# A change to a kernel

A Trainium2 kernel in Tile. Each change is traced through the code before it is run; then its result is given, and at the end why.

## The inputs

From the reference program:

~~~python
D_MODEL = 1024
BATCH = 1
SEQ = 1024
DEPTH = 2
BLOCK = 128
A_WIDTH = D_MODEL // 2
A_HEAD_DIM = 64
A_HEADS = A_WIDTH // A_HEAD_DIM
A_KV_HEADS = A_HEADS // 4
WINDOW = 128
B_WIDTH = D_MODEL - A_WIDTH
SSM_GROUP = 16
SSM_GROUPS = B_WIDTH // SSM_GROUP
SSM_STATE = 64
DT_MIN = 0.001
DT_MAX = 0.1
C_WIDTH = D_MODEL
C_HEADS = A_HEADS
C_HEAD_DIM = C_WIDTH // C_HEADS
C_KV_HEADS = C_HEADS // 4
IDX_HEADS = 8
IDX_DIM = 64
TOPK_MAX = 256
NUM_BUCKETS = 32
REL_MAX_DIST = 1024
EPS = 1e-6
NEG_INF = -1e30
EVEN_SPLITS = (A_WIDTH, A_KV_HEADS * A_HEAD_DIM, A_KV_HEADS * A_HEAD_DIM, A_WIDTH, B_WIDTH, B_WIDTH)
ODD_SPLITS = (C_WIDTH, C_KV_HEADS * C_HEAD_DIM, C_KV_HEADS * C_HEAD_DIM, C_WIDTH,
              IDX_HEADS * IDX_DIM, IDX_DIM, IDX_HEADS)
N_EVEN = (DEPTH + 1) // 2
N_ODD = DEPTH // 2
kernel_name = 'hybrid_swa_s5_dsa_block'
~~~

The reference program's inputs, by name, type and shape:

~~~text
x: float32 [1, 1024, 1024]
rel_bias: float32 [32, 8]
norm_g: float32 [2, 1024]
ev_w_in: float32 [1, 1024, 2304]
ev_w_out: float32 [1, 1024, 1024]
ev_q_norm_g: float32 [1, 64]
ev_k_norm_g: float32 [1, 64]
ev_sinks: float32 [1, 8]
ev_ssm_log_dt: float32 [1, 32]
ev_ssm_a_re: float32 [1, 32, 64]
ev_ssm_a_im: float32 [1, 32, 64]
ev_ssm_b_re: float32 [1, 32, 64, 16]
ev_ssm_b_im: float32 [1, 32, 64, 16]
ev_ssm_c_re: float32 [1, 32, 16, 64]
ev_ssm_c_im: float32 [1, 32, 16, 64]
ev_ssm_d: float32 [1, 32, 16]
ev_glu_w: float32 [1, 512, 1024]
ev_glu_b: float32 [1, 1024]
od_w_in: float32 [1, 1024, 3144]
od_w_out: float32 [1, 1024, 1024]
od_q_norm_g: float32 [1, 128]
od_k_norm_g: float32 [1, 128]
~~~

## The kernel

This version passes the check below. Parts that the changes do not touch are left out, as marked.

~~~python
import math
from contextlib import ExitStack
import concourse.bass as bass
import concourse.tile as tile
from concourse import mybir
from concourse._compat import with_exitstack
F32 = mybir.dt.float32
F32R = mybir.dt.float32r
BF16 = mybir.dt.bfloat16
I32 = mybir.dt.int32
U16 = mybir.dt.uint16
AF = mybir.ActivationFunctionType
OP = mybir.AluOpType
AX = mybir.AxisListType
PSUM = bass.MemoryType.PSUM
DRAM = bass.MemoryType.DRAM
L = 1024
D = 1024
NT = 8
EPS = 1e-6
NEG = -1e30
TOPK = 256
# ... lines 23 to 35 stand in the diff
QB = 5.6
AHEAD = 1
FB = 2.6
XB = 5
XH = 10
SQ_G = 3
SKIP = 1
QL = 6.5
QA = 4.4
EARLYA = 0
EARLY = 2
LATE = 0.7
FZ = 1152
def bc(ap, shape):
    return ap.to_broadcast(shape)
def rd(ap):
    return ap.bitcast(F32)
@with_exitstack
def tile_hybrid_swa_s5_dsa(
    ctx: ExitStack, tc: tile.TileContext,
    xT_in, rbias, ng, w0, wg, wo0, w1, wki, wo1, q0g, k0g, q1g, k1g, sinks, ldt_in, sa_in, sb_in, sc_in, sd_in,
    glub_in, outT, dbg=None,
):
    nc = tc.nc
    V, S, G, T = nc.vector, nc.scalar, nc.gpsimd, nc.tensor
    GE, CE = V, V
    dma = nc.sync.dma_start
    dbg = dbg or {}
    def pool(name, bufs=1, **kw):
        return ctx.enter_context(tc.tile_pool(name=name, bufs=bufs, **kw))
    def bcast_rows(ap, n):
        return bass.AP(tensor=ap.tensor, offset=ap.offset, ap=[[0, 128], [1, n]])
    dr = pool("dr", space=DRAM)
    const = pool("const")
    ps_tr = pool("ps_tr", bufs=2, space=PSUM)
    es_mm = ExitStack()
    ps_mm = es_mm.enter_context(tc.tile_pool(name="ps_mm", bufs=3, space=PSUM, reuse_waits="tile"))
    es_w = ExitStack()
    wp = es_w.enter_context(tc.tile_pool(name="wp", bufs=2, reuse_waits="tile"))
    WMAX = 256
    ident = const.tile([128, 128], F32, name="ident")
    V.memset(ident, 1.0)
    G.affine_select(out=ident, in_=ident, pattern=[[1, 128]], compare_op=OP.is_equal, fill=0.0,
# ... lines 79 to 85 left out
    G.memset(ones, 1.0)
# ... lines 87 to 89 left out
    def head_gains(sp):
# ... lines 91 to 94 left out
        for c, n in ((slice(0, 64), 64), (slice(64, 192), 128)):
# ... lines 96 to 104 left out
    def load_w(src):
# ... lines 106 to 108 left out
        with tc.high_priority():
            raw = raw_pools[i % len(raw_pools)].tile([128, 8, WMAX], F32, name="wraw", bufs=1)
            for k in range(0, 8, 2 if i == 0 else 8):
                ks = slice(k, k + 2 if i == 0 else 8)
# ... lines 113 to 115 left out
        hi = wp.tile([128, 8, WMAX], F32R, name="whi")
        lo = wp.tile([128, 8, WMAX], F32R, name="wlo")
        eng = V if i in LO_ON_V else G
        def piece(k, n):
            p_ = (slice(None), slice(k, k + n), slice(0, width))
            S.copy(hi[p_], raw[p_])
            eng.tensor_sub(lo[p_], raw[p_], rd(hi[p_]))
        return (hi, lo), [piece, WSTEP if i in LO_ON_V else 8, 0]
    class Stream:
        def __init__(self, specs):
            self.specs, self.got, self.i, self.todo, self.lazy, self.after = specs, [], 0, [], False, ()
        def step(self, n=2):
            if self.todo:
                piece, _, k = self.todo[0]
                with behind(self.after):
                    piece(k, n)
                self.todo[0][2] += n
                if k + n == 8:
                    self.todo.pop(0)
        def flush(self):
            with tc.high_priority():
                while self.todo:
                    self.step(self.todo[0][1])
        def prefetch(self, n):
            while len(self.got) < n:
                self.flush()
                hl, todo = load_w(self.specs[len(self.got)])
                self.got.append(hl)
                self.todo.append(todo)
            if not self.lazy:
                self.flush()
        def get(self, n=1):
            r = []
            for _ in range(n):
                self.prefetch(min(self.i + 2, len(self.specs)))
                r.append(self.got[self.i])
                self.i += 1
            return r if n > 1 else r[0]
    last_rstd = [None]
    def rstd_of(pool_, ms, n, name):
        r = pool_.tile([128, 4], F32, name=name)[:, :n]
        G.tensor_scalar(r, ms, EPS, None, op0=OP.add)
        last_rstd[0] = G.tensor_tensor(r, r, neghalf[:, :n], op=OP.pow).ins
        return r
    def mean_square(acc, n, r):
        ps = ps_tr.tile([128, 8], F32, name="tr")[:, :n]
        for i in range(n):
            T.matmul(ps[:, i:i + 1], acc[:, i * 128:(i + 1) * 128], ones[:, 0:1], start=True, stop=True)
        V.tensor_scalar(r, ps, 1.0 / D, EPS, op0=OP.mult, op1=OP.add)
        G.tensor_tensor(r, r, neghalf[:, :n], op=OP.pow)
    def proj_rows(ps, hT, toks, w, c0, c1):
        hi, lo = w
        for k in range(8):
            a, b = hT[0][:, k, toks], hT[1][:, k, toks]
# ... lines 170 to 175 stand in the diff
            ts = slice(t0 + i, t0 + i + n)
            o = ps[:, i:i + n]
            for k in range(8):
                a, b = hi[:, k, c0:c0 + 128], lo[:, k, c0:c0 + 128]
# ... lines 180 to 185 stand in the diff
        ki = sp.tile([128, n], I32, name="exi", bufs=2)
        V.tensor_scalar(a, xin, 88.0, -87.0, op0=OP.min, op1=OP.max)
        V.tensor_scalar(kf, a, 1.0 / math.log(2.0), MAGIC, op0=OP.mult, op1=OP.add)
        V.tensor_scalar(kf, kf, MAGIC, None, op0=OP.subtract)
        V.scalar_tensor_tensor(a, kf, -0.693359375, a, op0=OP.mult, op1=OP.add)
        V.scalar_tensor_tensor(a, kf, 0.693359375 - math.log(2.0), a, op0=OP.mult, op1=OP.add)
        V.tensor_scalar(pl, a, 1.0 / 5040.0, None, op0=OP.mult)
        for d_ in (720.0, 120.0, 24.0, 6.0, 2.0, 1.0):
            V.scalar_tensor_tensor(pl, pl, 1.0 / d_, a, op0=OP.add, op1=OP.mult)
        V.tensor_scalar(ki, kf, 127.0, 8388608.0, op0=OP.add, op1=OP.mult)
        V.scalar_tensor_tensor(o, pl, 1.0, ki.bitcast(F32), op0=OP.add, op1=OP.mult)
    g1r_d = dr.tile([8, FZ], F32, name="g1r_d")
    g_d = dr.tile([8, 128, FZ], F32, name="g_d")
    qT_d = dr.tile([4, 128, L], F32, name="qT_d")
    ga_d = dr.tile([4, 128, L], F32, name="ga_d")
    gb_d = dr.tile([4, 128, L], F32, name="gb_d")
    att_d = dr.tile([4, 128, L], F32, name="att_d")
    y_d = dr.tile([4, 8, 16, 8, 128], F32, name="y_d")
    hT_d = dr.tile([D, L], F32, name="hT_d")
    r_d = dr.tile([8, 128], F32, name="r_d")
    u_d = dr.tile([4, 8, 16, 8, 128], F32, name="u_d")
    q1_d = dr.tile([8, 128, 8, 128], F32, name="q1_d")
    o1_d = dr.tile([4, 128, 8, 128], F32, name="o1_d")
    g1_d = dr.tile([8, 128, 8, 128], F32, name="g1_d")
    def skewed(h, z0, n):
        return bass.AP(tensor=g_d.tensor, offset=g_d.offset + h * 128 * FZ + z0, ap=[[FZ - 1, 128], [1, n]])
    wstream = Stream([w0[i] for i in range(9)] + [wg[i] for i in range(2)] + [wo0[i % 4] for i in range(8)]
                     + [w1[i] for i in (0, 1) + tuple(2 + "0123kvabcd".index(c) for c in PROJ1)] + [wo1[i % 4] for i in range(8)])
    es_stg = ExitStack()
    stg = es_stg.enter_context(tc.tile_pool(name="stg", bufs=2, reuse_waits="tile"))
    es_kv = ExitStack()
    kvp = es_kv.enter_context(tc.tile_pool(name="kv", bufs=1, side="right", reuse_waits="tile"))
    kT = kvp.tile([128, 3, L], F32R, name="kT")
    vt = kvp.tile([128, NT, 128], F32, name="vt")
    es_h0 = ExitStack()
    hp = es_h0.enter_context(tc.tile_pool(name="h0", bufs=1, reuse_waits="tile"))
    hT = (hp.tile([128, 8, L], F32R, name="hT_hi"), hp.tile([128, 8, L], F32R, name="hT_lo"))
# ... lines 223 to 227 left out
    ups = [ps_s5.tile([128, 512], F32, name="ps5") for _ in range(3)] + [ps_mm.tile([128, 512], F32, name="mm")]
    with tc.tile_pool(name="x0", bufs=1, reuse_waits="tile") as xp:
# ... lines 230 to 238 left out
        with tc.manual_schedule(engines={mybir.EngineType.SP}):
            xts.append(xp.tile([128, L], F32, name="xt", bufs=XB))
            wstream.prefetch(1)
            for k in range(1, XB):
                x_load(k)
        w = wstream.get()
        acc = xp.tile([128, L], F32, name="acc")
        for k in range(8):
# ... lines 247 to 251 left out
            for c in range(0, L, 512 if k == 0 else L):
                cs_ = slice(c, c + (512 if k == 0 else L))
                S.activation(hT[0][:, k, cs_], xt[:, cs_], AF.Copy, scale=gain[:, 0, k:k + 1])
                V.scalar_tensor_tensor(hT[1][:, k, cs_], xt[:, cs_], gain[:, 0, k:k + 1], rd(hT[0][:, k, cs_]),
                                       op0=OP.mult, op1=OP.subtract)
            if k:
                sq = xp.tile([128, L], F32, name="sq", bufs=2)
                S.activation(sq, xt, AF.Square)
                (G if k < SQ_G else V).tensor_add(acc, acc, sq)
            else:
                S.activation(acc, xt, AF.Square)
            for half in range(2):
                for f in range(2):
                    o, hs = ups[2 * f + half], slice(half * 512, half * 512 + 512)
# ... lines 266 to 275 left out
        dma(rb, bass.AP(tensor=r_d.tensor, offset=r_d.offset, ap=[[0, 128], [1, L]]))
        V.tensor_scalar(rr[:, 1], rr[:, 0], 0.125, None, op0=OP.mult)
    def norm_heads(ps, nh, dh, gain=None, t=None):
        st = stg.tile([128, 256], F32, name="st", bufs=4)[:, :nh * dh].rearrange("p (h d) -> p h d", h=nh)
        ms = stg.tile([128, 4], F32, name="nms", bufs=2)
        for h in range(nh):
            S.activation(st[:, h], ps[:, h * dh:(h + 1) * dh], AF.Square,
                         scale=dh ** -0.5 if t is None else rr[:, 1, t:t + 1], accum_out=ms[:, h:h + 1])
        r = rstd_of(stg, ms[:, :nh], nh, "nr")
        if t is not None:
            G.tensor_tensor(r, r, bc(rr[:, 0, t:t + 1], [128, nh]), op=OP.mult)
        for h in range(nh):
            S.activation(st[:, h], ps[:, h * dh:(h + 1) * dh], AF.Copy, scale=r[:, h:h + 1])
        if gain is not None:
            G.tensor_mul(st, st, bc(gain, [128, nh, dh]))
        return st
    def q_chunk(c):
        w = wstream.get()
        for i in range(NT):
            ps = ps_mm.tile([128, 512], F32, name="mm")
            proj_rows(ps[:, :256], hT, slice(i * 128, (i + 1) * 128), w, 0, 256)
# ... lines 297 to 300 left out
            qt = stg.tile([128, 512], F32, name="gst", bufs=2)[:, :256].rearrange("p (j t) -> p j t", j=2)
            S.copy(qt, pt[:, 0:2, :])
            dma(qT_d[2 * c:2 * c + 2, :, i * 128:(i + 1) * 128].rearrange("j p t -> p j t"), qt)
    def gate_chunk(dst, f0):
        w = wstream.get()
        for f in range(2):
            for half in range(2):
                ps = ps_mm.tile([128, 512], F32, name="mm")
                proj_cols(ps, hT, half * 512, w, f * 128, 256)
                st = stg.tile([128, 512], F32, name="gst", bufs=2)
                V.tensor_mul(st, ps, rb[:, half * 512:(half + 1) * 512])
                dma(dst[f0 + f, :, half * 512:(half + 1) * 512], st)
# ... lines 313 to 321 left out
    with tc.tile_pool(name="s5p", bufs=1, side="right", reuse_waits="tile") as sp:
# ... lines 323 to 341 left out
        V.tensor_scalar(k, ang, 1.0 / (2 * math.pi), MAGIC, op0=OP.mult, op1=OP.add)
        V.tensor_scalar(k, k, MAGIC, None, op0=OP.subtract)
# ... lines 344 to 346 left out
        V.scalar_tensor_tensor(r, k, -c1, ang, op0=OP.mult, op1=OP.add)
        V.scalar_tensor_tensor(r, k, -c2, r, op0=OP.mult, op1=OP.add)
        V.scalar_tensor_tensor(r, k, -c3, r, op0=OP.mult, op1=OP.add)
# ... lines 350 to 352 left out
        V.tensor_scalar(tt, tt, -1.0, math.pi / 2, op0=OP.mult, op1=OP.add)
# ... lines 354 to 360 left out
        V.tensor_scalar(nre, nre, -1.0, None, op0=OP.add)
# ... lines 362 to 370 left out
        G.memset(CB, 0.0)
# ... lines 372 to 396 left out
        def unit(e):
# ... lines 398 to 400 left out
            V.tensor_scalar(small(0), small(0), -0.5, 1.5, op0=OP.mult, op1=OP.add)
# ... lines 402 to 408 left out
        for lv in range(4):
            n = 1 << lv
            er, ei = (bc(ue[:, lv, i, :, None], [128, 16, n]) for i in range(2))
            ts = [t[:, :16 * n].rearrange("p (j n) -> p j n", n=n) for t in tm]
            V.tensor_mul(ts[0], T16[:, 0, :, 0:n], er)
            V.tensor_mul(ts[1], T16[:, 1, :, 0:n], ei)
            V.tensor_mul(ts[2], T16[:, 1, :, 0:n], er)
            V.tensor_mul(ts[3], T16[:, 0, :, 0:n], ei)
            V.tensor_sub(T16[:, 0, :, n:2 * n], ts[0], ts[1])
            V.tensor_add(T16[:, 1, :, n:2 * n], ts[2], ts[3])
# ... lines 419 to 430 left out
    def u_chunk(cc):
        w = cc and wstream.get()
        for f in range(2):
            q = 2 * cc + f
            uT = s5.tile([128, 8, 128], F32, name="uT", bufs=2)
            for half in range(2):
                hs = slice(half * 512, half * 512 + 512)
                if cc:
                    ps = ps_mm.tile([128, 512], F32, name="mm")
# ... lines 440 to 449 left out
    w = wstream.get()
    for i in range(NT):
        ps = ps_mm.tile([128, 512], F32, name="mm")
        proj_rows(ps[:, :256], hT, slice(i * 128, (i + 1) * 128), w, 0, 256)
        S.activation(vt[:, i], ps[:, 128:256], AF.Copy, scale=rr[:, 0, i:i + 1])
# ... lines 455 to 458 left out
        if i % 4 == 3:
            ts = slice((i - 3) * 128, (i + 1) * 128)
            for kv in range(2):
                hs = slice(kv * 64, kv * 64 + 64)
                S.copy(kT[hs, kv, ts], pt[hs])
                V.tensor_sub(kT[hs, 2, ts], pt[hs], rd(kT[hs, kv, ts]))
                S.copy(kT[64 - kv * 64:128 - kv * 64, kv, ts], pt[hs])
    with tc.tile_pool(name="bias0", bufs=1, side="right", reuse_waits="tile") as bp:
# ... lines 467 to 477 left out
    G.memset(M, 0.0)
    X = s5q.tile([128, 4, 2, 129], F32, name="X")
    G.memset(X[:, :, :, 0:1], 0.0)
    def s5_quarter(qi):
        js = slice(4 * qi, 4 * qi + 4)
# ... lines 483 to 486 left out
        def cmul(eng, o, a, b_re, b_im, n, neg=False):
            b2 = [128, 2, 4, n]
            t, u = ((tmpg if eng is G else tmp)()[:, :8 * n].rearrange("p (t j n) -> p t j n", t=2, j=4)
                    for _ in range(2))
# ... lines 491 to 501 left out
        for lv, n in enumerate((1, 2, 4)):
# ... lines 503 to 506 left out
        cmul(G, W[:, :, :, 0, :], CT[:, :, js], pw[:, 0, 0, js, None], pw[:, 0, 1, js, None], 16, neg=True)
        for lv, n in enumerate((1, 2, 4)):
            for a0 in range(0, n, 2):
                m = min(2, n)
                cmul(G, Wf[:, :, :, 16 * (n + a0):16 * (n + a0 + m)], Wf[:, :, :, 16 * a0:16 * (a0 + m)],
# ... lines 512 to 546 left out
        for part, pp in enumerate((pr, pi)):
# ... lines 548 to 552 left out
        t1, t2, t3, t4 = (tmp() for _ in range(4))
# ... lines 554 to 560 left out
        for y_, t_ in ((yr, t1), (yi, t3)):
            for j in range(4):
                V.tensor_tensor_scan(v4(y_)[:, j], bc(R8[:, 4 * qi + j:4 * qi + j + 1], [128, 128]), v4(t_)[:, j],
                                     0.0, op0=OP.mult, op1=OP.add)
        V.tensor_mul(v4(t1), v4(yr), Tb[:, 0])
        V.tensor_mul(v4(t3), v4(yi), Tb[:, 1])
        for g2 in range(2):
            gs = slice(g2 * 64, g2 * 64 + 64)
# ... lines 569 to 571 left out
        for g2 in range(2):
            gs = slice(g2 * 64, g2 * 64 + 64)
# ... lines 574 to 588 left out
        dma(g_d[h], bass.AP(tensor=g1r_d.tensor, offset=g1r_d.offset + h * FZ, ap=[[0, 128], [1, FZ]]))
# ... lines 590 to 611 left out
    G.affine_select(out=bm, in_=bm, pattern=[[0, 8], [-1, 256]], compare_op=OP.is_ge, fill=NEG,
                    base=128, channel_multiplier=1)
    G.affine_select(out=bm, in_=bm, pattern=[[0, 8], [1, 256]], compare_op=OP.is_ge, fill=NEG,
                    base=-1, channel_multiplier=-1)
    def swa_q(b):
# ... lines 617 to 621 left out
        for kv in range(2):
            q_ = (slice(64 - kv * 64, 128 - kv * 64), slice(4 * kv, 4 * kv + 4))
            V.tensor_sub(qT[q_], qr[q_], rd(qT[q_]))
        return qT
    def swa_scores(b, kv, qT):
# ... lines 627 to 630 left out
        hs = slice(4 * kv, 4 * kv + 4)
        lo_rows = slice(kv * 64, kv * 64 + 64)
        for g in range(4):
# ... lines 634 to 639 left out
            V.tensor_tensor_reduce(s[:, g, :w], o, bm[:, h, 256 - w:], 1.0, -3e38, OP.add, OP.max, mx[:, g:g + 1])
# ... lines 641 to 647 left out
        if kv:
            G.tensor_mul(s[:, :, :w], s[:, :, :w], bc(den[:, :, None], [128, 4, w]))
# ... lines 650 to 694 left out
    with tc.high_priority():
        for half in range(2):
            hs = slice(half * 512, half * 512 + 512)
# ... lines 698 to 702 left out
    wstream.after = (yi.ins,)
# ... lines 704 to 711 left out
    for half in range(2):
        ca = tuple(cps[1 - half].tile([128, 8, 512], F32R, name=f"cat_{n}") for n in ("hi", "lo"))
# ... lines 714 to 719 left out
    for i in range(2):
        whi, wlo = wstream.get()
        wstream.after = ()
        for half in range(2):
            t0 = half * 512
            ca = cat[half]
            for n2 in range(2):
                n = 2 * i + n2
                pp = []
                for part in (1, 0):
                    ps = ps_mm.tile([128, 512], F32, name="mm")
# ... lines 731 to 743 left out
                G.tensor_mul(gt_, gt_, sg)
                V.scalar_tensor_tensor(sg, pp[1], glub[:, n:n + 1], gt_, op0=OP.add, op1=OP.mult)
                S.copy(ca[0][:, 4 + n], sg)
                V.tensor_sub(ca[1][:, 4 + n], sg, rd(ca[0][:, 4 + n]))
    for half in range(2):
        for g in range(4):
# ... lines 750 to 755 left out
            G.tensor_mul(at, at, sb)
# ... lines 757 to 761 left out
    hp1 = es_h1.enter_context(tc.tile_pool(name="h1", bufs=1, reuse_waits="tile"))
    h1T = (hp1.tile([128, 8, L], F32R, name="h1T_hi"), hp1.tile([128, 8, L], F32R, name="h1T_lo"))
    xp1 = es_c.enter_context(tc.tile_pool(name="x1", bufs=1, reuse_waits="tile"))
    for half in range(2):
        hs = slice(half * 512, half * 512 + 512)
# ... lines 767 to 772 left out
        for f in range(8):
            if f % 2 == 0:
                w = wstream.get()
            ps = ps_mm.tile([128, 512], F32, name="mm")
# ... lines 777 to 779 left out
            if f:
                sq = xp1.tile([128, 512], F32, name="sq1", bufs=2)
                S.activation(sq, xs[f], AF.Square)
                (V if f == 7 else G).tensor_add(acc, acc, sq)
# ... lines 784 to 789 left out
        ps = ps_tr.tile([128, 512], F32, name="tr")
        T.matmul(ps, ones, dg.rearrange("p i t -> p (i t)"), start=True, stop=True)
        rb1 = xp1.tile([128, 512], F32, name="acc1", bufs=2)
        S.copy(rb1, ps)
        for f in range(8):
            V.scalar_tensor_tensor(xs[f], xs[f], gain[:, 1, f:f + 1], rb1, op0=OP.mult, op1=OP.mult)
            S.copy(h1T[0][:, f, hs], xs[f])
            (V if f % 2 else G).tensor_sub(h1T[1][:, f, hs], xs[f], rd(h1T[0][:, f, hs]))
        if half == 0:
            es_c0.close()
            raw_pools.append(es_c.enter_context(tc.tile_pool(name="wp2", bufs=1, side="right", reuse_waits="tile")))
    ki_raw = []
    for k in range(0, 8, 3):
        n = min(3, 8 - k)
        t_ = stg.tile([128, 256], F32, name="st", bufs=4)[:, :n * 72].rearrange("p (k c) -> p k c", k=n)
        dma(t_, wki[:, k:k + n])
        ki_raw.append((slice(k, k + n), t_))
    wstream.prefetch(21)
    raw_pools.pop()
    es_c.close()
    es_m = ExitStack()
    mp = es_m.enter_context(tc.tile_pool(name="masks", bufs=1, side="right", reuse_waits="tile"))
    es_sc = ExitStack()
    tk = es_sc.enter_context(tc.tile_pool(name="sc", bufs=1, reuse_waits="tile"))
    es_i = ExitStack()
    ip = es_i.enter_context(tc.tile_pool(name="idx", bufs=1, side="right", reuse_waits="tile"))
    es_px = ExitStack()
    ps_x = es_px.enter_context(tc.tile_pool(name="ps_i", bufs=3, space=PSUM, reuse_waits="tile"))
    kiT = ip.tile([128, 2, L], F32R, name="kiT")
    for n, t_ in (("sg", BF16), ("lw", U16)):
        tk.tile([128, L], t_, name=n)
    sc = {b: tk.tile([128, 128 * (b + 1)], F32, name=f"sc{b}") for b in (7, 6, 5, 4, 3, 2)}
    qiT = [ip.tile([128, 8, n], F32R, name=f"qiT{n}") for n in (256, 512)]
    wstream.lazy = True
    w = [ip.tile([128, 8, 72], F32R, name=f"wki_{n}") for n in ("hi", "lo")]
    for ks, t_ in ki_raw:
        S.copy(w[0][:, ks], t_)
        G.tensor_sub(w[1][:, ks], t_, rd(w[0][:, ks]))
# ... lines 828 to 833 stand in the diff
        for k in range(8):
            a, b = w[0][:, k, :72], w[1][:, k, :72]
            T.matmul(ps[:72], a, h1T[0][:, k, hs], start=(k == 0), stop=False)
            T.matmul(ps[:72], a, h1T[1][:, k, hs], start=False, stop=False)
            T.matmul(ps[:72], b, h1T[0][:, k, hs], start=False, stop=(k == 7))
        S.copy(kiT[:64, 0, hs], ps[:64])
        V.tensor_sub(kiT[:64, 1, hs], ps[:64], rd(kiT[:64, 0, hs]))
        S.copy(kiT[64:, 0, hs], ps[:64])
        S.copy(kiT[64:, 1, hs], rd(kiT[:64, 1, hs]))
        S.copy(wiT[:, hs], ps[64:72])
        pt = ps_tr.tile([128, 4, 8], F32, name="tr")
        for i in range(4):
            T.transpose(pt[:, i], wiT[:, half * 512 + i * 128:half * 512 + (i + 1) * 128], ident[:8, :8])
        V.tensor_scalar(wi[:, 4 * half:4 * half + 4], pt, 8.0 ** -0.5, 0.125, op0=OP.mult, op1=OP.mult)
    last_qi = [None]
    def index_queries(half):
        t0, n = (512, 512) if half else (256, 256)
        for f in range(4):
            ps = ps_mm.tile([128, 512], F32, name="mm")
            proj_cols(ps, h1T, t0, (wa, wb)[f // 2], (f % 2) * 128, n, n)
            for u in range(2):
                up, dn = slice(u * 64, u * 64 + 64), slice(64 - u * 64, 128 - u * 64)
                last_qi[0] = S.copy(qiT[half][up, 2 * f + u], ps[up, :n]).ins
# ... lines 857 to 869 stand in the diff
        nch = 1 if w <= 512 else 2
        n = w // nch
        for c in range(nch):
            o = sc[b][:, c * n:(c + 1) * n]
            for h in range(8):
                ps = ps_x.tile([128, 512], F32, name="psi")
                T.matmul(ps[:, :n], qT[:, h, :], kiT[:, 0, c * n:(c + 1) * n], start=True, stop=False)
                up = slice(h % 2 * 64, h % 2 * 64 + 64)
                T.matmul(ps[:, :n], qT[up, h, :], kiT[up, 1, c * n:(c + 1) * n], start=False, stop=True)
                r = ip.tile([128, 512], F32, name="relu", bufs=3)
                S.activation(r[:, :n], ps[:, :n], AF.Relu)
# ... lines 881 to 893 stand in the diff
    kT = tuple(akv.tile([128, 2, L], F32R, name=f"k1T_{n}") for n in ("hi", "lo"))
    vh = tuple(akv.tile([128, NT, 256], F32R, name=f"v1_{n}") for n in ("hi", "lo"))
    def head_rows(to):
        w = wstream.get()
        for i in range(NT):
            ps = ps_two[i % 2].tile([128, 512], F32, name="mm")
            proj_rows(ps[:, :256], h1T, slice(i * 128, (i + 1) * 128), w, 0, 256)
            wstream.step()
            to(i, ps)
    def to_k(i, ps):
        st = norm_heads(ps, 2, 128, gk1)
        pt = ps_tr.tile([128, 4, 128], F32, name="tr")
        for kv in range(2):
            T.transpose(pt[:, kv, :], st[:, kv], ident)
        hi = kT[0][:, :, i * 128:(i + 1) * 128]
        S.copy(hi, pt[:, 0:2, :])
        V.tensor_sub(kT[1][:, :, i * 128:(i + 1) * 128], pt[:, 0:2, :], rd(hi))
    def to_v(i, ps):
        S.copy(vh[0][:, i], ps[:, :256])
        V.tensor_sub(vh[1][:, i], ps[:, :256], rd(vh[0][:, i]))
    def to_q(c):
        def f(i, ps):
            st = norm_heads(ps, 2, 128)
            pt = ps_tr.tile([128, 4, 128], F32, name="tr")
            for j in range(2):
                T.transpose(pt[:, j, :], st[:, j], ident)
            qt = stg.tile([128, 512], F32, name="gst", bufs=2)[:, :256].rearrange("p (j t) -> p j t", j=2)
# ... lines 921 to 931 stand in the diff
            for half in range(2):
                ps = ps_two[half].tile([128, 512], F32, name="mm")
                proj_cols(ps, h1T, half * 512, w, f * 128)
                wstream.step(4)
# ... lines 936 to 942 stand in the diff
            ps_two = (ps_mm, es_pm.enter_context(tc.tile_pool(name="ps_m1", bufs=3, space=PSUM, reuse_waits="tile")))
        if c in "abcd":
            gate_chunk1("abcd".index(c))
        else:
            head_rows(to_k if c == "k" else to_v if c == "v" else to_q(int(c)))
    wstream.lazy = False
    wstream.flush()
    es_pm.close()
    ones_b = const.tile([128, 1], BF16, name="ones_b")
    V.memset(ones_b, 1.0)
    mk = {}
    sh = {}
    for b in range(2, NT):
        sh[b] = tk.tile([128, 128 * (b + 1)], BF16, name=f"sh{b}")
        S.copy(sh[b], sc[b].bitcast(BF16).rearrange("p (n u) -> p n u", u=2)[:, :, 1])
    cnts = {p: tk.tile([128, 32, len(p)], F32, name=f"cnt{p[0]}") for p in PAIRS}
    def count(blocks, it, thr):
        cnt = cnts[blocks][:, it]
        for j, b in enumerate(blocks):
            junk = tk.tile([128, 128 * (blocks[-1] + 1)], BF16, name=f"junk{blocks[0]}")
            V.tensor_scalar(junk[:, :128 * (b + 1)], sh[b] if it < 16 else sh[b].bitcast(U16),
                            thr if isinstance(thr, float) else thr[:, j:j + 1],
                            None, op0=OP.is_ge, op1=OP.add, accum_out=cnt[:, j:j + 1])
        y = tk.tile([128, len(blocks)], I32 if it < 16 else F32, name=f"y{blocks[0]}{it // 16}", bufs=2)
        V.tensor_scalar(y, cnt, TOPK - 0.5, -1.0 if it == 0 else float(1 << (31 - it)) * (1 if it < 16 else -1),
                        op0=OP.is_lt, op1=OP.mult)
        return y
    def search_high(blocks, it, thr):
        y = count(blocks, it, 0.0 if it == 0 else thr.bitcast(F32))
        new = tk.tile([128, len(blocks)], I32, name=f"thr{blocks[0]}", bufs=3)
        if it == 0:
            V.tensor_single_scalar(new, y, 1 << 30, op=OP.bitwise_xor)
        elif it < 15:
            V.scalar_tensor_tensor(new, y, 1 << (30 - it), thr, op0=OP.bitwise_xor, op1=OP.bitwise_xor)
        else:
            V.tensor_tensor(new, y, thr, op=OP.bitwise_xor)
        return new
    def low_halves(blocks, th):
# ... lines 981 to 986 left out
        for j, b in enumerate(blocks):
# ... lines 988 to 994 left out
    def search_low(blocks, it, thr):
# ... lines 996 to 998 left out
        if it == 16:
            V.tensor_scalar(new, y, 49152.0, None, op0=OP.add)
        elif it < 31:
            V.scalar_tensor_tensor(new, y, float(1 << (30 - it)), thr, op0=OP.add, op1=OP.add)
# ... lines 1003 to 1005 left out
    def tie_mask(blocks, th, lt):
        nb = len(blocks)
        v = tk.tile([128, nb], I32, name=f"v{blocks[0]}")
        V.tensor_tensor(v, th, lt, op=OP.bitwise_xor)
# ... lines 1010 to 1013 left out
        V.tensor_scalar(need, need, -1.0, float(TOPK), op0=OP.mult, op1=OP.add)
        for j, b in enumerate(blocks):
# ... lines 1016 to 1021 left out
            V.tensor_tensor_scan(sc[b], bc(ones_b, [128, w]), e_, 0.0, op0=OP.mult, op1=OP.add)
            V.scalar_tensor_tensor(e_, sc[b], need[:, j:j + 1], e_, op0=OP.is_gt, op1=OP.mult)
            mk[b] = mp.tile([128, w], BF16, name=f"mk{b}")
            V.scalar_tensor_tensor(mk[b], e_, NEG, lt_, op0=OP.mult, op1=OP.add)
# ... lines 1026 to 1040 left out
    G.memset(mk0, 0.0)
    G.affine_select(out=mk0, in_=mk0, pattern=[[-1, 128]], compare_op=OP.is_ge, fill=NEG,
# ... lines 1043 to 1047 left out
    def dsa_q(pool_, qr):
        qT = tuple(pool_.tile([128, 4, 128], F32R, name=f"q1T_{n}", bufs=2) for n in ("hi", "lo"))
# ... lines 1050 to 1056 left out
    def dsa_scores(pool_, s_tile, b, kv, qT, ss):
# ... lines 1058 to 1061 left out
        for g in range(4):
# ... lines 1063 to 1065 left out
            for i, c0 in enumerate(range(0, w, n)):
                o = ps_q.tile([128, 512], F32, name="pq")[:, :n]
                ks = slice(c0, c0 + n)
                bt = akv.tile([128, 512], F32, name="bt", bufs=6)[:, :n]
                last_ttr[1] = dma(bt, skewed(h, 1023 - 128 * b + c0, n)).ins
                with behind(last_rstd):
                    if b < 2:
                        G.tensor_add(bt[:, w - 128:], bt[:, w - 128:], mk0)
                    else:
                        G.tensor_add(bt, bt, mk[b][:, ks])
# ... lines 1076 to 1078 left out
                ttr = V.tensor_tensor_reduce(s[:, ks], o, bt, -1.0, 3e38 if i == 0 else mn[:, g:g + 1],
                                       OP.add, OP.min, mn[:, 4 * i + g:4 * i + g + 1])
                last_ttr[0] = ttr.ins
                last = c0 + n == w
                if last:
                    nm = mn[:, 4 * i + g:4 * i + g + 1]
                    S.activation(s, s, AF.Exp, scale=-1.0, bias=nm, accum_out=den[:, g:g + 1])
                    V.reciprocal(den[:, g:g + 1], den[:, g:g + 1])
                    if NORM_ON[g] == "P":
                        G.tensor_mul(s, s, bc(den[:, g:g + 1], [128, w]))
                    elif NORM_ON[g] == "V":
                        V.tensor_scalar(s, s, den[:, g:g + 1], None, op0=OP.mult)
                    else:
                        S.activation(s, s, AF.Copy, scale=den[:, g:g + 1])
                yield
    def pieces(b):
        return 4 if b < 4 else 8
    def dsa_tr(pool_, ss, t):
# ... lines 1097 to 1099 left out
        pT = tuple(pool_.tile([128, 512], F32R, name=f"pT1_{n}", bufs=2) for n in ("hi", "lo"))
# ... lines 1101 to 1104 left out
    def dsa_out(pool_, b, kv, ss, pT, po, between):
        vs = slice(kv * 128, (kv + 1) * 128)
# ... lines 1107 to 1114 left out
    class Filler:
        def __init__(self, gen):
            self.gen, self.owed = gen, 0.0
        def __call__(self, us):
            self.owed += us
            while self.owed > 0:
                got = next(self.gen, None)
                if got is None:
                    break
                self.owed -= got
    def run_units(units, pool_of, s_tile_of, finish, quota, first, hooks):
# ... lines 1126 to 1128 left out
                if i not in raw:
                    raw[i] = dsa_q_load(*units[i])
                if pool_of(i) and i not in qs:
                    qs[i] = dsa_q(pool_of(i), raw[i])
        def start(i):
            queries(i)
            ss = []
            ready.append(ss)
            return dsa_scores(pool_of(i), s_tile_of(i), *units[i], qs[i], ss)
        queries(0)
        queries(1)
        for _ in start(0):
            pass
        fill(first)
        pT = dsa_tr(pool_of(0), ready[0], 0)
        for i, (b, kv) in enumerate(units):
            hooks.get(i, lambda: None)()
            po = ps_mm.tile([128, 512], F32, name="mm")
            n = i + 1
            last = n == len(units)
            gen, todo = (iter(()), 0) if last else (start(n), pieces(units[n][0]))
            queries(i + 2)
            steps = max(1, b - (EARLYA if i < 8 else EARLY))
            done = [0]
            q = quota(i)
            def between(t):
                want = min(todo, -(-todo * (t + 1) // steps))
                while done[0] < want:
                    next(gen, None)
                    done[0] += 1
                    if i not in (8, 15) or t >= SKIP:
                        fill((1.0 - LATE) * q / todo)
                if i not in (8, 15) or t >= SKIP:
                    fill((LATE if todo else 1.0) * q / (b + 1))
                if t == b and not last:
                    for _ in gen:
                        pass
# ... lines 1166 to 1191 stand in the diff
    ps_two = (ps_mm, ps_mm)
    def finish_a(b, kv, po):
        ao = stg.tile([128, 512], F32, name="gst", bufs=2).rearrange("p (g k) -> p g k", g=4)
        dma(ao, g1_d[b, :, 4 * kv:4 * kv + 4])
        V.scalar_tensor_tensor(ao, po.rearrange("p (g k) -> p g k", g=4), 0.5, ao, op0=OP.mult, op1=OP.mult)
        dma(o1_d[b, :, 4 * kv:4 * kv + 4], ao)
    def attn_T():
        return tuple(ap_[0].tile([128, 8, 512], F32R, name=f"aT_{n}", bufs=1) for n in ("hi", "lo"))
    def gated(o, gv):
        V.scalar_tensor_tensor(gv, o, 0.5, gv, op0=OP.mult, op1=OP.mult)
    def to_aT(b, kv, gv, aT):
        qc = slice((b % 4) * 128, (b % 4 + 1) * 128)
        S.copy(aT[0][:, 4 * kv:4 * kv + 4, qc], gv)
        V.tensor_sub(aT[1][:, 4 * kv:4 * kv + 4, qc], gv, rd(aT[0][:, 4 * kv:4 * kv + 4, qc]))
    def out_pieces(half, aT, ahead=None):
        if half:
            order = [(0, 0), (1, 0), (0, 1), (1, 1), (2, 0), (2, 1), (3, 0), (3, 1)]
        else:
            order = [(c, th) for c in range(4) for th in range(2)]
        ws = {}
        for i, (c, th) in enumerate(order):
            if c not in ws:
                ws[c] = wstream.get()
            hi, lo = ws[c]
            for f2 in range(2):
                if ahead and i < 2:
                    ahead(2 * i + f2)
                toks = slice(th * 256, th * 256 + 256)
                rows = slice(c * 256 + f2 * 128, c * 256 + f2 * 128 + 128)
                ts = slice(half * 512 + th * 256, half * 512 + th * 256 + 256)
                hr = stg.tile([128, 256], F32, name="st", bufs=4)
                dma(hr, hT_d[rows, ts])
                ps = ps_mm.tile([128, 512], F32, name="mm")[:, :256]
                for k in range(8):
                    a, b = hi[:, k, f2 * 128:f2 * 128 + 128], lo[:, k, f2 * 128:f2 * 128 + 128]
                    T.matmul(ps, a, aT[0][:, k, toks], start=(k == 0), stop=False)
                    T.matmul(ps, a, aT[1][:, k, toks], start=False, stop=False)
                    T.matmul(ps, b, aT[0][:, k, toks], start=False, stop=(k == 7))
                    if k == 3:
                        if not half or i > 2:
                            with paced():
                                wstream.step()
                        yield 1.3
                V.tensor_add(hr, ps, hr)
                dma(outT[rows, ts], hr)
# ... lines 1237 to 1243 stand in the diff
        if i <= 8:
            p, w = fp, 512 if i % 2 else 640
        else:
            p, w = ap_[0] if i % 2 else tp[0], L
        return lambda: p.tile([128, w], F32, name=f"s1_{i % 2}", bufs=4)
    def finish(i, b, kv, po):
        if b < 4:
            finish_a(b, kv, po)
            return
        if i == 8:
            es_f.close()
            tp.append(es_a.enter_context(tc.tile_pool(name="att_r", bufs=1, side="right", reuse_waits="tile")))
        with tc.issue_after(last_ttr[1]):
            gv = tp[0].tile([128, 4, 128], F32, name="gat1", bufs=8)
            dma(gv, g1_d[b, :, 4 * kv:4 * kv + 4])
        gated(po.rearrange("p (g k) -> p g k", g=4), gv)
        kept.append((b, kv, gv))
        if len(kept) == GB:
            fill(100.0)
            aT = attn_T()
            def convert(t):
                with paced():
                    for k_ in kept[2 * t:min(2 * t + 2, GB)]:
                        to_aT(*k_, aT)
            convert(0)
            kept.append(aT)
            fill.gen, fill.owed = out_pieces(1, aT, lambda t: convert(t + 1)), 0.0
        elif len(kept) > GB:
            to_aT(b, kv, gv, kept[GB])
    def first_half():
        fill(100.0)
        es_h1.close()
        ap_.append(es_a.enter_context(tc.tile_pool(name="att_l", bufs=1, reuse_waits="tile")))
        aT = attn_T()
        with tc.issue_after(last_ttr[0]), tc.issue_after(last_ttr[1]):
            for b in range(4):
# ... lines 1280 to 1283 left out
        fill.gen, fill.owed = out_pieces(0, aT), 0.0
    wstream.lazy = True
    with tc.manual_schedule(engines={mybir.EngineType.PE}):
        run_units(units, pool_of, s_tile_of, finish, lambda i: QA if i < 8 else QB if i < 15 else QL, 5.2, {8: first_half})
        fill(100.0)
# ... lines 1289 to 1295 left out
def _lay(inputs):
    import numpy as _np
    a = {k: _np.asarray(v) for k, v in inputs.items()}
    def chunks(w, width=256):
# ... lines 1300 to 1308 left out
    o = {
        'xT': a['x'][0].T, 'rbias': a['rel_bias'].T, 'ng': a['norm_g'].reshape(2, 8, 128).transpose(2, 0, 1),
        'w0': chunks(_np.concatenate([u[:, :256], w[:, 512:768], u[:, 256:], w[:, :512], ga, w[:, 1792:]], axis=1)),
        'wg': a['ev_glu_w'][0].reshape(4, 8, 16, 1024).swapaxes(1, 2).reshape(4, 128, 2, 2, 256).transpose(3, 1, 0, 2, 4).reshape(2, 128, 8, 256),
        'wo0': chunks(wo),
        'w1': chunks(_np.concatenate([w1[:, 2560:3072], w1[:, :2560]], axis=1)),
        'wki': chunks(w1[:, 3072:], 72)[0], 'wo1': chunks(a['od_w_out'][0]),
# ... lines 1316 to 1323 left out
def kernel(**inputs):
# ... lines 1325 to 1327 left out
    from concourse import mybir as _mybir
    from concourse.bass_utils import run_bass_kernel_spmd as _run
# ... lines 1330 to 1341 left out
~~~

## The check

Each version is built for the chip and then run in the instruction-level simulator with its race detector on. The run must end, and the outputs must be finite and agree with the reference within bounds. A version can fail by a data race, a semaphore race, a deadlock, NaN or inf, wrong values, a read of memory that it has not written, or a refusal by the build. The simulator fills memory that was never written with NaN and refuses most reads of bytes that still belong to an earlier tile. Tile gives a tile its slot at its first write; tiles of one tag take their slots in the order in which the code first writes them, while other ready work may be reordered; a deadlock over slots is found when the kernel is built. The race detector takes semaphore waits and drains, with what follows from them, as order. Queue order serves between TensorE's matmuls and transposes, except in the row-tile case below; on another engine it does not order a compute instruction's write after an earlier compute instruction's read, whatever the distance. It also counts as data races, when nothing orders them, two engines on one PSUM bank and 32-partition quadrant, reads included; two matmuls from different row tiles of one tiling mode into one bank and quadrant; and two Pool instructions in which different Q7 cores both read or both write the same 16 partitions, the cores being counted from each operand's start partition. A wait on an engine's compute instruction covers its earlier compute instructions. Most reads of SBUF or PSUM bytes last written under another tensor's name are refused, padding included.

## Change 1, to the kernel above

~~~diff
--- before.py
+++ after.py
@@ -23,13 +23,14 @@
 BUCKET_LO = [0, 1, 2, 3, 4, 5, 6, 7, 8, 9, 10, 11, 12, 13, 14, 15, 16, 21, 27, 35, 46, 59, 77, 99,
              128, 166, 216, 280, 363, 470, 609, 790]
 SWA_AHEAD = 4
-GATES_BEFORE = 2
-PROJ1 = "01kv23abcd"
+PROJ1 = "a01kv23bcd"
 PX_UNTIL = 4
 WI_F = 3
 PAIRS = ((2, 3), (4, 5), (6, 7))
-SC_ORDER = (2, 3, 4, 5, 6, 7)
-SC_ON_G = []
+SC_A = 1.0
+SC_B = 1.0
+SC_C = 1.0
+SC_D = 0.0
 GB = 7
 NORM_ON = "AAVV"
 WSTEP = 2
@@ -170,6 +171,7 @@
             T.matmul(ps, a, hi[:, k, c0:c1], start=(k == 0), stop=False)
             T.matmul(ps, a, lo[:, k, c0:c1], start=False, stop=False)
             T.matmul(ps, b, hi[:, k, c0:c1], start=False, stop=(k == 7))
+    tick = [None]
     def proj_cols(ps, hT, t0, w, c0, n=512, m=512):
         hi, lo = w
         for i in range(0, m, n):
@@ -180,6 +182,8 @@
                 T.matmul(o, a, hT[0][:, k, ts], start=(k == 0), stop=False)
                 T.matmul(o, a, hT[1][:, k, ts], start=False, stop=False)
                 T.matmul(o, b, hT[0][:, k, ts], start=False, stop=(k == 7))
+                if tick[0]:
+                    tick[0](n * 1.26e-3)
     MAGIC = 12582912.0
     def exp_of(sp, o, xin, n):
         a, kf, pl = (sp.tile([128, n], F32, name=f"ex{i}", bufs=2) for i in range(3))
@@ -828,6 +832,34 @@
     wa, wb = wstream.get(2)
     wiT = ip.tile([8, L], F32, name="wiT")
     wi = ip.tile([128, NT, 8], F32, name="wi")
+    def gate1_store(f, half, ps):
+        st = stg.tile([128, 512], F32, name="gst", bufs=2)
+        S.activation(st, ps, AF.Tanh, scale=0.5)
+        V.scalar_tensor_tensor(st, st, 1.0, ps, op0=OP.add, op1=OP.mult)
+        dma(g1_d[half * 4:half * 4 + 4, :, f].rearrange("b p t -> p b t"), st.rearrange("p (b t) -> p b t", b=4))
+    def gate_pieces(chunks, step=None):
+        ws = [wstream.get() for _ in chunks]
+        for half in range(2):
+            for c, (hi, lo) in zip(chunks, ws):
+                for f in range(2):
+                    ps = ps_mm.tile([128, 512], F32, name="mm")
+                    for i in range(0, 512, 256):
+                        ts = slice(half * 512 + i, half * 512 + i + 256)
+                        o = ps[:, i:i + 256]
+                        for k in range(8):
+                            a, b = hi[:, k, f * 128:f * 128 + 128], lo[:, k, f * 128:f * 128 + 128]
+                            T.matmul(o, a, h1T[0][:, k, ts], start=(k == 0), stop=False)
+                            T.matmul(o, a, h1T[1][:, k, ts], start=False, stop=False)
+                            T.matmul(o, b, h1T[0][:, k, ts], start=False, stop=(k == 7))
+                            if step:
+                                yield 0.325
+                            elif k % 4 == 3 and k + i < 256:
+                                yield 1.3
+                    gate1_store(2 * c + f, half, ps)
+                    if step:
+                        step(2)
+                    else:
+                        yield 1.3
     def index_keys(half):
         ps = ps_mm.tile([128, 512], F32, name="mm")
         hs = slice(half * 512, half * 512 + 512)
@@ -857,13 +889,6 @@
                 if half and f == WI_F and not u:
                     wstream.after = (last_qi[0],)
                 V.tensor_sub(qiT[half][dn, 2 * f + u], ps[up, :n], rd(qiT[half][up, 2 * f + u]))
-    index_keys(0)
-    index_queries(0)
-    index_keys(1)
-    index_queries(1)
-    wstream.flush()
-    wstream.after = ()
-    wstream.lazy = False
     def index_scores(b):
         qT = qiT[b // 4][:, :, (b % 4 - (0 if b // 4 else 2)) * 128:][:, :, :128]
         w = 128 * (b + 1)
@@ -881,13 +906,42 @@
                 if h == 0:
                     V.tensor_scalar(o, r[:, :n], wi[:, b, 0:1], None, op0=OP.mult)
                 else:
-                    (G if (b, c) in SC_ON_G else V).scalar_tensor_tensor(o, r[:, :n], wi[:, b, h:h + 1], o, op0=OP.mult, op1=OP.add)
+                    V.scalar_tensor_tensor(o, r[:, :n], wi[:, b, h:h + 1], o, op0=OP.mult, op1=OP.add)
+                yield n
         dg = sc[b][:, w - 128:w]
         G.affine_select(out=dg, in_=dg, pattern=[[-1, 128]], compare_op=OP.is_ge, fill=NEG,
                         base=0, channel_multiplier=1)
-    with tc.high_priority():
-        for b in SC_ORDER:
-            index_scores(b)
+    def all_scores():
+        for b in range(2, NT):
+            yield from index_scores(b)
+    todo, owed = all_scores(), [0.0]
+    def beside(us):
+        owed[0] += us
+        with tc.high_priority():
+            while owed[0] > 0:
+                n = next(todo, None)
+                if n is None:
+                    owed[0] = -1e9
+                else:
+                    owed[0] -= SC_A * (n / 960 + 0.06)
+    with tc.manual_schedule(engines={mybir.EngineType.PE}):
+        index_keys(0)
+        index_queries(0)
+        tick[0] = beside
+        owed[0] = -SC_B
+        index_keys(1)
+        index_queries(1)
+        wstream.flush()
+        wstream.after = ()
+        wstream.lazy = True
+        gates = gate_pieces((0,), wstream.step)
+        owed[0] += SC_D
+        while owed[0] > -1e8:
+            got = next(gates, None)
+            beside(100.0 if got is None else got / SC_C)
+        for _ in gates:
+            pass
+        tick[0] = None
     es_i.close()
     es_a = ExitStack()
     akv = es_a.enter_context(tc.tile_pool(name="akv", bufs=1, side="right", reuse_waits="tile"))
@@ -921,11 +975,6 @@
             S.copy(qt, pt[:, 0:2, :])
             dma(q1_d[i, :, 2 * c:2 * c + 2], qt)
         return f
-    def gate1_store(f, half, ps):
-        st = stg.tile([128, 512], F32, name="gst", bufs=2)
-        S.activation(st, ps, AF.Tanh, scale=0.5)
-        V.scalar_tensor_tensor(st, st, 1.0, ps, op0=OP.add, op1=OP.mult)
-        dma(g1_d[half * 4:half * 4 + 4, :, f].rearrange("b p t -> p b t"), st.rearrange("p (b t) -> p b t", b=4))
     def gate_chunk1(c):
         w = wstream.get()
         for f in range(2):
@@ -936,7 +985,9 @@
                 gate1_store(2 * c + f, half, ps)
     ps_two = (ps_mm, ps_mm)
     wstream.lazy = True
-    for i, c in enumerate(PROJ1[:GATES_BEFORE - 4]):
+    for i, c in enumerate(PROJ1):
+        if not i or c in "cd":
+            continue
         if i == PX_UNTIL:
             es_px.close()
             es_pm = ExitStack()
@@ -1166,26 +1217,6 @@
                     return dsa_tr(pool_of(n), ready[0], 0)
             pT = dsa_out(pool_of(i), b, kv, ready.pop(0), pT, po, between)
             finish(i, b, kv, po)
-    def gate_pieces(chunks):
-        ws = [wstream.get() for _ in chunks]
-        for half in range(2):
-            for c, (hi, lo) in zip(chunks, ws):
-                for f in range(2):
-                    ps = ps_mm.tile([128, 512], F32, name="mm")
-                    for i in range(0, 512, 256):
-                        ts = slice(half * 512 + i, half * 512 + i + 256)
-                        o = ps[:, i:i + 256]
-                        for k in range(8):
-                            a, b = hi[:, k, f * 128:f * 128 + 128], lo[:, k, f * 128:f * 128 + 128]
-                            T.matmul(o, a, h1T[0][:, k, ts], start=(k == 0), stop=False)
-                            T.matmul(o, a, h1T[1][:, k, ts], start=False, stop=False)
-                            T.matmul(o, b, h1T[0][:, k, ts], start=False, stop=(k == 7))
-                            if k == 3:
-                                yield 1.3
-                        if i == 0:
-                            yield 1.3
-                    gate1_store(2 * c + f, half, ps)
-                    yield 1.3
     es_f = ExitStack()
     fp = es_f.enter_context(tc.tile_pool(name="att_a", bufs=1, side="right", reuse_waits="tile"))
     ps_q = es_a.enter_context(tc.tile_pool(name="ps_q", bufs=3, space=PSUM, reuse_waits="tile"))
@@ -1237,7 +1268,7 @@
                 yield 1.3
     units = [(b, kv) for kv in range(2) for b in range(4)] + [(b, kv) for b in range(4, NT) for kv in range(2)]
     ap_, tp, kept = [], [], []
-    fill = Filler(gate_pieces(range(GATES_BEFORE, 4)))
+    fill = Filler(gate_pieces((2, 3)))
     def pool_of(i):
         return fp if i <= 8 else ap_ and ap_[0]
     def s_tile_of(i):
~~~

### Trace

Step 1, the diff in order.
- Constants: `GATES_BEFORE`, `SC_ORDER` and `SC_ON_G` go; `PROJ1` becomes `"a01kv23bcd"`; `SC_A`, `SC_B`, `SC_C` are 1.0 and `SC_D` is 0.0. The spec list of `wstream` follows `PROJ1`.
- `tick = [None]` is added, and `proj_cols` calls `tick[0](n * 1.26e-3)` inside its k loop.
- `gate1_store` and `gate_pieces` move up. They touch tag `gst`, tag `mm` and `g1_d`; `step` is new.
- The straight sequence of `index_keys` and `index_queries` is removed from its old place.
- `index_scores` becomes a generator with `yield n` per head, and its accumulation is always on V.
- `all_scores`, `beside` and a PE `manual_schedule` block interleave scores with projections. Buffers are `qiT`, `kiT`, `wi`, `sc`, tag `psi` (3 slots) and tag `relu` (3 slots).
- The projection loop skips entry 0 and `c`, `d`; the filler takes `gate_pieces((2, 3))`.

Step 2, the weight order. The specs before w1 number 9 + 2 + 8 = 19, so `prefetch(21)` covers w1 chunks 0 and 1 at indices 19 and 20. Index 21 is now `a`, then `0,1,k,v,2,3,b,c,d` at 22 to 30. The consumers are `wstream.get(2)` for 19 and 20, `gate_pieces((0,), ...)` for 21, and the loop, which takes `0 1 k v 2 3 b` at 22 to 28. `gate_pieces((2, 3))` then takes 29 and 30. Every chunk meets its own user, and `"abcd".index("b")` gives 1. This agrees.

Step 3, the stepping of chunk 22. `get()` for index 21 calls `prefetch(23)`, which loads spec 22 and leaves its pieces in `todo`, since `lazy` is True. `gate_pieces` calls `step(2)` once per (half, f), four times, which is k = 0, 2, 4, 6; at `k + n == 8` the entry is popped. The two `whi` slots rotate 19, 20, 21, 22, so 22 takes the slot of `wb`, whose last matmuls are in `index_queries(1)`, emitted earlier. Nothing remains open here.

Step 4, the closing of `es_px`. `PX_UNTIL` is 4, and `PROJ1[4]` is now `v`; the pool `ps_i` closes there. Its users are the score matmuls, all emitted before `es_i.close()`, provided `todo` is drained. The driving loop runs until `owed[0]` is -1e9, which is set only when `next(todo, None)` returns None, and each exhausted gate adds 100.0. It therefore drains.

Step 5, the source operands of a score unit. `index_scores(b)` reads `qT[:, h, :]` with `qT = qiT[b // 4][:, :, ...]`. For b = 2 and 3 this is `qiT[0]`, written by `index_queries(0)`, which is emitted in full before `tick[0] = beside`. The key columns 0:384 and 0:512 and `wi[:, 2]`, `wi[:, 3]` come from `index_keys(0)`. These are complete.

For b = 4 and up, `b // 4` is 1, so the source is `qiT[1]`, written by `index_queries(1)`: `S.copy(qiT[half][up, 2 * f + u], ps[up, :n])` and `V.tensor_sub(qiT[half][dn, 2 * f + u], ...)`. Head h is written only by pass f = h // 2, after the `proj_cols` of that pass returns. The question is whether a b = 4 unit can be emitted while its f is still ahead.

Step 6, the budget run by hand. `owed[0] = -SC_B` is -1.0. `index_keys(1)` has its own matmuls and no tick. `index_queries(1)` calls `proj_cols` with n = m = 512, so each f makes one trip over i and eight ticks of 512 * 1.26e-3 = 0.64512. Ticks 1–8 belong to f = 0, 9–16 to f = 1, 17–24 to f = 2 and 25–32 to f = 3. `beside` emits a unit while the balance is above zero, then deducts `n / 960 + 0.06`.

- b = 2: w = 384, one chunk, n = 384, 0.46 per head, 3.68 for eight heads.
- b = 3: n = 512, 0.59333 per head, 4.74667 in all; total 8.42667.
- b = 4: w = 640, two chunks, n = 320, 0.39333 per head.

At tick 15 the earned sum is -1 + 9.6768 = 8.6768, above 8.42667, so b = 4, h = 0 is emitted. Head 0 was written at the end of f = 0.

At tick 16 the sum is 9.32192. Head 1 needs more than 8.82 and is emitted; it also belongs to f = 0. The spent sum is then 9.21333, the balance 0.10859 is still positive, and head 2 is emitted. Tick 16 is inside `proj_cols` at k = 7 of f = 1, before the copies that write `qiT[1][:, 2]`.

Step 7, whether something nevertheless puts the write first. That margin is slim, so later trips are worth counting. At tick 17 (f = 2, k = 0) the sum is 9.96704, above 9.60667; head 3 is emitted, and f = 1 has written it by then. At tick 18 the sum is 10.61216, above 10.0 and 10.39333: heads 4 and 5 are emitted at k = 1 of f = 2, though f = 2 writes them only after tick 24. At tick 19 the sum is 11.25728, above 10.78667 and 11.18: heads 6 and 7 follow, and f = 3 writes those after tick 32. The disagreement covers whole passes.

Dependencies are drawn from the access history in program order. The read of `qiT[1][:, 4, 0:128]` has no earlier writer in that tile, so the later `S.copy` becomes a write after a read and waits for the matmul. `manual_schedule` on PE keeps the matmul ahead of the f = 3 matmuls. `tc.high_priority()` can only bring these matmuls sooner. No wait makes the matmul follow the copy.

Step 8, whether this is a deadlock instead. The f = 2 copies wait for PSUM results of f = 2 and for the early score matmul; that matmul waits for `kiT`, a `psi` slot and earlier writes, none of which depend on the f = 2 copies. No cycle forms from it. The tile `qiT512` already has its slot from the f = 0 write, so the address is defined while the bytes of heads 4 to 7 hold either nothing or an earlier tenant's data.

Step 9, the remaining places. `kiT` columns 320:640 for b = 4, c = 1 come from `index_keys(1)`, emitted before any tick. `wi[:, 4:8]` likewise. `gate1_store` in its new place uses `gst` and `g1_d` with unchanged shapes. The score operation on V has SBUF operands `r`, `wi` and `o`, all written before use.

Step 10, the weighing. One fault stands and it holds on every schedule: score matmuls of b = 4 read slices of `qiT[1]` that no instruction has written at that point. The simulator should refuse the read, or find NaN in it, at that matmul, before any output could be compared. The forecast is a read of unwritten or foreign memory.

Verdict before the run: it reads memory that it has not written, or goes out of bounds (chance of passing: 3 in 100).

### Result

The version read memory that it had not written, or went out of bounds.

~~~text
RuntimeError: Attempt to read data for sbuf tensor qiT512_5372 (id: 615) accessed memory that's potentially conflicting with
  - wraw_5219 (line 111, id: 593)
~~~

## Trying a fix

Steps 6 and 7 found it: score matmuls of b = 4 reach heads of `qiT[1]`, the `qiT512` in the message, before `index_queries(1)` writes them; the bytes of the refused read still belong to `wraw`. A repair must hold each unit until its head's copies are emitted, whatever the pacing constants.

~~~diff
--- before.py
+++ after.py
@@ -879,4 +879,5 @@
         V.tensor_scalar(wi[:, 4 * half:4 * half + 4], pt, 8.0 ** -0.5, 0.125, op0=OP.mult, op1=OP.mult)
     last_qi = [None]
+    heads = [0, 0]
     def index_queries(half):
         t0, n = (512, 512) if half else (256, 256)
@@ -890,4 +891,5 @@
                     wstream.after = (last_qi[0],)
                 V.tensor_sub(qiT[half][dn, 2 * f + u], ps[up, :n], rd(qiT[half][up, 2 * f + u]))
+                heads[half] = 2 * f + u + 1
     def index_scores(b):
         qT = qiT[b // 4][:, :, (b % 4 - (0 if b // 4 else 2)) * 128:][:, :, :128]
@@ -898,4 +900,6 @@
             o = sc[b][:, c * n:(c + 1) * n]
             for h in range(8):
+                while heads[b // 4] <= h:
+                    yield 0
                 ps = ps_x.tile([128, 512], F32, name="psi")
                 T.matmul(ps[:, :n], qT[:, h, :], kiT[:, 0, c * n:(c + 1) * n], start=True, stop=False)
@@ -923,4 +927,6 @@
                 if n is None:
                     owed[0] = -1e9
+                elif n == 0:
+                    break
                 else:
                     owed[0] -= SC_A * (n / 960 + 0.06)
~~~

A unit of head h is emitted only after both writes of that head, so every read has its writer earlier in program order. A yield of 0 leaves the credit untouched, and `break` prevents an endless loop. After `index_queries(1)` all eight heads are open, so the drain still ends. The kept credit makes a burst of score matmuls before the first gate matmuls; `psi` and `relu` slots should turn over normally. A second, hidden fault in the moved gate work remains the main risk. Chance of passing: 85 in 100.

The patched version passed the check.

The run confirms that the fault is gone and that `heads` and the `break` end cleanly; no hunk was tested alone, and the patched version was not run on a chip. It cures the fault. By the budget, heads 6 and 7 of block 5 were premature too, and because the generator goes in order a held head also holds the units behind it: by tick 32 the patch has emitted only heads 0 to 5 of the first chunk of block 4, so the later units of blocks 4 and 5 move into the gate work. The forecast's burst "before the first gate matmuls" is misplaced: `next(gates, None)` emits three gate matmuls first. By the code, a coarser hold in `all_scores` would also serve.

## Why change 1 failed

The rule comes from the code, and the run bears it out: a read emitted before its producer gets no dependence on it. Here a time budget, not the producer, decided when the read was emitted.

The passing kernel ran `index_queries(1)` whole before its loop over `SC_ORDER`, so every query head had its writer earlier in the program.

By the code, a chip would score stale bytes as queries (not run).

The trace in hindsight. The trace's forecast was right, and steps 5 to 7 decided it: the head-to-pass map, then the budget by hand, whose sums agree when recounted. Step 9 is false in one detail: of `kiT` columns 320:640 only 512:640 come from `index_keys(1)`, while 320:512 come from `index_keys(0)`; both are emitted before any tick, so its conclusion stands. Step 8 left open whether the bytes were empty or a former tenant's; the message names a former tenant. Step 10's alternative, refusal or NaN, is settled as refusal. The patched version passed with the pacing constants unchanged.

To carry over. When a generator of consumers is driven by a time budget from inside the producer's loop, run the budget by hand and compare each consumer's emission with the write of the very slice it reads, since a read emitted first gets no dependence on the later write.
